# A change to a kernel

A Trainium2 kernel in Tile. Each change is traced through the code before it is run; then its result is given, and at the end why.

## The inputs

From the reference program:

~~~python
D_MODEL = 1024
BATCH = 1
SEQ = 1024
DEPTH = 1
DEC_BATCH = 8
DEC_SEQ = 16
PAST_LEN = 128
CHUNK = 64
LEFT_CHUNKS = 8
ATTN_REACH = LEFT_CHUNKS * CHUNK
N_HEADS_A = 8
HEAD_DIM_A = 64
D_A = N_HEADS_A * HEAD_DIM_A
REL_CLIP = 128
N_REL = 2 * REL_CLIP + 1
MLP_CHUNK = 128
N_GROUPS_B = 4
D_B = 512
GROUP_DIM_B = D_B // N_GROUPS_B
D_FF = ((8 * D_MODEL // 3 + 255) // 256) * 256
CONV_W = 3
N_BRANCH = 2
D_IN = 3 * D_A + 2 * D_B + N_BRANCH * D_MODEL
EPS = 1e-6
kernel_name = 'streaming_band_attn_spatial_gating_convffn'
_first_inputs = setup_inputs
_narrow_inputs = setup_inputs
~~~

The reference program's inputs, by name, type and shape:

~~~text
x_prompt: float32 [1, 1024, 1024]
x_sample: float32 [8, 16, 1024]
cache_attn_k: float32 [1, 8, 128, 8, 64]
cache_attn_v: float32 [1, 8, 128, 8, 64]
cache_ffn_conv: float32 [1, 8, 2, 2816]
c_prompt: float32 [1, 1024]
c_sample: float32 [8, 1024]
norm1_g: float32 [1, 1024]
norm2_g: float32 [1, 1024]
w_ada: float32 [1, 1024, 6144]
b_ada: float32 [1, 6144]
w_in: float32 [1, 1024, 4608]
q_norm_g: float32 [1, 64]
k_norm_g: float32 [1, 64]
rel_bias: float32 [1, 8, 257]
v_norm_g: float32 [1, 512]
w_spatial: float32 [1, 4, 128, 128]
b_spatial: float32 [1, 4, 128]
w_out_a: float32 [1, 512, 1024]
w_out_b: float32 [1, 512, 1024]
w_out: float32 [1, 1024, 1024]
w_ffn_in: float32 [1, 1024, 5632]
ffn_conv_w: float32 [1, 3, 2816]
ffn_conv_b: float32 [1, 2816]
w_ffn_out: float32 [1, 2816, 1024]
~~~

## The kernel

This version passes the check below. Parts that the changes do not touch are left out, as marked.

~~~python
from contextlib import ExitStack
from itertools import zip_longest
import concourse.bass as bass
import concourse.tile as tile
from concourse import mybir
from concourse._compat import with_exitstack
from concourse.masks import make_identity
F32 = mybir.dt.float32
F32R = mybir.dt.float32r
AF = mybir.ActivationFunctionType
ALU = mybir.AluOpType
AX = mybir.AxisListType
P = 128
D = 1024
KD = D // P
SEQ = 1024
NTP = SEQ // P
NT = NTP + 1
TOK = NT * P
CH = 384
NC = TOK // CH
QB = TOK // 4
DB, DS = 8, 16
H, DH = 8, 64
DA = H * DH
NPAIR = H // 2
NREL = 257
BAND = 640
DFF = 2816
NF = DFF // P
EPS = 1e-6
NEG = -1.0e30
@with_exitstack
def tile_layer(ctx: ExitStack, tc: tile.TileContext, io):
    nc = tc.nc
    pe, act, dve, pool, sp = nc.tensor, nc.scalar, nc.vector, nc.gpsimd, nc.sync
    ctx_h = ExitStack()
    const = ctx.enter_context(tc.tile_pool(name="const", bufs=1))
    xp = ctx.enter_context(tc.tile_pool(name="xp", bufs=1))
    wp = ctx.enter_context(tc.tile_pool(name="wp", bufs=9))
    wst = ctx.enter_context(tc.tile_pool(name="wst", bufs=5))
    slot = ctx.enter_context(tc.tile_pool(name="slot", bufs=14))
    psums = ctx.enter_context(ExitStack())
    banks = {}
    def psum_phase(mm, tp, s):
        psums.close()
        pl = psums.enter_context(tc.tile_pool(name=f"psum{mm}{tp}{s}", bufs=1, space=bass.MemoryType.PSUM))
        banks.update(pool=pl, mm=mm, tp=tp, s=s)
    psum_phase(3, 3, 1)
    dram = ctx.enter_context(tc.tile_pool(name="dram", bufs=1, space=bass.MemoryType.DRAM))
    def dap(t, off, ap):
        return bass.AP(tensor=t.tensor, offset=t.offset + off, ap=ap)
    def stile(n, name, dt=F32):
        t = slot.tile([P, 1152], dt, tag="s", name=name)
        return t[:, :n]
    def mmps(name, n=512):
        return banks["pool"].tile([P, 512], F32, tag="mm", name=name, bufs=banks["mm"])[:, :n]
    def tpps(name, n=512):
        return banks["pool"].tile([P, 512], F32, tag="tp", name=name, bufs=banks["tp"])[:, :n]
    def sps2(name):
        return banks["pool"].tile([P, 2, 512], F32, tag="s", name=name, bufs=banks["s"])
    def split(hi, lo, src, eng=None):
        act.activation(hi, src, AF.Copy)
        (eng or dve).tensor_tensor(lo, src, hi.bitcast(F32), ALU.subtract)
    def load_w(src, shape, name, eng=None):
        n = 1
        for s in shape:
            n *= s
        st = wst.tile([P, 512], F32, tag="wst", name=f"{name}s")
        dst = st[:, :n]
        if len(shape) == 2:
            dst = dst.rearrange("p (a b) -> p a b", a=shape[0])
        if len(shape) == 3:
            dst = dst.rearrange("p (c a b) -> p c a b", c=shape[0], a=shape[1])
            for i in range(shape[0]):
                sp.dma_start(dst[:, i], src[:, i])
        else:
            sp.dma_start(dst, src)
        w = wp.tile([P, 2, 512], F32R, tag="w", name=name)
        split(w[:, 0, :n], w[:, 1, :n], st[:, :n], eng)
        return w
    def mm3(ps, pairs):
        n = len(pairs)
        for i, (ah, al, bh, bl) in enumerate(pairs):
            pe.matmul(ps, lhsT=ah, rhs=bh, start=(i == 0), stop=False)
            pe.matmul(ps, lhsT=ah, rhs=bl, start=False, stop=False)
            pe.matmul(ps, lhsT=al, rhs=bh, start=False, stop=(i == n - 1))
    def mm_tok(ps, xT, w, t, n):
        c, o = divmod(t * P, CH)
        hi, lo = xT[0][c], xT[1][c]
        mm3(ps, [(hi[:, k, o:o + P], lo[:, k, o:o + P], w[k][:, 0, :n], w[k][:, 1, :n]) for k in range(len(w))])
    def mm_feat(ps, xT, w, o, c):
        hi, lo = xT[0][c], xT[1][c]
        mm3(ps, [(w[k][:, 0, o:o + P], w[k][:, 1, o:o + P], hi[:, k, :], lo[:, k, :]) for k in range(len(w))])
    def new_xT(name):
        return [[xp.tile([P, KD, CH], F32R, tag=f"x{a}{c}", name=f"{name}{a}{c}") for c in range(NC)] for a in range(2)]
    ident = const.tile([P, P], F32, name="ident")
    make_identity(nc, ident)
    mhalf = const.tile([P, 4], F32, name="mhalf")
    pool.memset(mhalf, -0.5)
    def rstd_of(ss, n, width, pl, name):
        r = pl.tile([P, n], F32, tag=f"rs{n}", name=name, bufs=3)
        pool.tensor_scalar(r, ss, 1.0 / width, EPS, ALU.mult, ALU.add)
        pool.tensor_tensor(r, r, mhalf[:, 0:n], ALU.pow)
        return r
    NPAR = 2 * KD + KD + KD + 4 * NF + 1
    parT = const.tile([P, P], F32, name="parT")
    G2 = const.tile([P, KD, 9], F32, name="G2")
    S2 = const.tile([P, KD, 9], F32, name="S2")
    ada_d = dram.tile([3, P, 512], F32, name="ada_d")
    mb_d = dram.tile([KD, P, TOK], F32, name="mb_d")
    ga_d = dram.tile([KD, P, TOK], F32, name="ga_d")
    x1_d = dram.tile([TOK, D], F32, name="x1_d")
    aT_d = [dram.tile([P, TOK], F32, name=f"aT_d{f}") for f in range(NF)]
    rel_d = dram.tile([H, 512], F32, name="rel_d")
    relx_d = dram.tile([H, P, 512], F32, name="relx_d")
    x_p = io["x_prompt"].rearrange("b s d -> (b s) d")
    x_s = io["x_sample"].rearrange("b s d -> (b s) d")
    def xrows(t):
        return x_p[t * P:(t + 1) * P, :] if t < NTP else x_s
    w_in = io["w_in"][0]
    w_ada = io["w_ada"][0]
    cond = ctx_h.enter_context(tc.tile_pool(name="cond", bufs=1))
    cT = cond.tile([P, KD, 32], F32, name="cT")
    bp = ctx_h.enter_context(tc.tile_pool(name="bp", bufs=1))
    G1 = bp.tile([P, KD, 9], F32, name="G1")
    S1 = bp.tile([P, KD, 9], F32, name="S1")
    craw = stile(D, "craw")
    parr = cond.tile([P, P], F32, name="parr")
# ... lines 130 to 132 left out
    def load_x(c):
        buf = xp.tile([P, 3, D], F32, tag=f"x{c}2", name=f"xin{c}") if c < 2 else None
        for t in range(3 * c, 3 * c + 3):
            xts[t] = stile(D, f"x{t}") if buf is None else buf[:, t - 3 * c, :]
            sp.dma_start(xts[t], xrows(t))
            little()
            yield
    small = []
    def little():
        if small:
            sp.dma_start(*small.pop(0))
    def feat_rows(t):
        return t.rearrange("o (f p) -> (o f) p", p=P)
# ... lines 146 to 148 left out
    for src, n in rowsrc:
# ... lines 150 to 153 left out
    def load_ada(q):
        for u in (0, 2, 1, 3):
            dst = stile(D, f"adaw0_{q}_{u}").rearrange("p (k n) -> p k n", k=4)
            c0 = (u // 2) * D + q * 256
            r0 = (u % 2) * 512
            sp.dma_start(dst, w_ada[r0:r0 + 512, c0:c0 + 256].rearrange("(k r) n -> r k n", k=4))
            little()
            ada_u[q, u] = dst
            yield
    def both(*gens):
        for _ in zip_longest(*gens):
            pass
    both(load_ada(0), load_x(0))
    def load_block(src, n0, n, name, nk=KD, eng=None):
        return [load_w(src[k * P:(k + 1) * P, n0:n0 + n], [n], f"{name}_{k}", eng) for k in range(nk)]
    def load_pairs(src, n0, name, nk=KD):
        w = []
        for k in range(0, nk, 2):
            t = load_w(src[k * P:(k + 2) * P, n0:n0 + 256].rearrange("(k r) n -> r k n", k=2), [2, 256], f"{name}_{k}")
            w += [t[:, :, 0:256], t[:, :, 256:512]]
        return w
# ... lines 175 to 177 left out
    ps = tpps("cps")
# ... lines 179 to 181 left out
    def normalise(xt, pl, jk, nm):
        ss = pl.tile([P, 1], F32, tag="ss", name=f"{nm}ss", bufs=4)
        act.activation(jk, xt, AF.Square, accum_out=ss)
        r = rstd_of(ss, 1, D, pl, f"{nm}r")
        dve.tensor_scalar(xt, xt, r, None, ALU.mult)
    def transpose_k(c, k, xs, nm):
        ps = tpps(f"{nm}ps{c}_{k}", CH)
        for i in range(3):
            pe.transpose(ps[:, i * P:(i + 1) * P], xs[i][:, k * P:(k + 1) * P], ident)
        return ps
    def modulate(xT, c, k, x, G, S, pl, nm, tag="modt", bufs=3):
        npr = CH if c < NC - 1 else CH - P
        t = pl.tile([P, CH], F32, tag=tag, name=f"{nm}t{c}_{k}", bufs=bufs)
        hi, lo = xT[0][c][:, k, :], xT[1][c][:, k, :]
# ... lines 196 to 221 left out
    def ada_T(sb, g):
        pst = tpps(f"adat{g}")
        for b in range(4):
            pe.transpose(pst[:, b * P:(b + 1) * P], sb[:, b * P:(b + 1) * P], ident)
        return pst.rearrange("p (b j r) -> p j b r", b=4, j=4)
    def bc9(v):
        return v.unsqueeze(2).to_broadcast([P, KD, 9])
    h1T = new_xT("h1T")
    wv = []
    NE = 5
    vbps = [mmps(f"vbps{t}") for t in range(3)]
    jps = sps2("jps").rearrange("p a b -> p (a b)")
    def mm_tok_k(ps, xT, w, t, k, n):
        c, o = divmod(t * P, CH)
        ah, al = xT[0][c][:, k, o:o + P], xT[1][c][:, k, o:o + P]
        pe.matmul(ps, lhsT=ah, rhs=w[:, 0, :n], start=(k == 0), stop=False)
        pe.matmul(ps, lhsT=ah, rhs=w[:, 1, :n], start=False, stop=False)
        pe.matmul(ps, lhsT=al, rhs=w[:, 0, :n], start=False, stop=(k == KD - 1))
    def vb_early(q, c):
        for k in (2 * q, 2 * q + 1):
            for t in range(3 * c, min(3 * c + 3, NE)):
                mm_tok_k(vbps[t], h1T, wv[k], t, k, 512)
    def load_wv(q):
        for k in (2 * q, 2 * q + 1):
            wv.append(load_w(w_in[k * P:(k + 1) * P, 2048:2560], [512], f"wv_{k}", pool))
    def ada_mm(q):
        ps = tpps(f"adaps0_{q}", P)
        for k in range(KD):
            for j in range(4):
                pe.matmul(ps[32 * j:32 * j + 32, :], lhsT=cT[:, k, :], rhs=ada_u[q, 2 * (j // 2) + k // 4][:, k % 4, (j % 2) * P:(j % 2 + 1) * P], start=(k == 0), stop=(k == KD - 1))
        return ps
    def shift_scale(q, ps):
        sb = bp.tile([P, P], F32, tag="adasb", name=f"adasb0_{q}", bufs=2)
        dve.tensor_copy(sb, ps)
        pst = tpps(f"adat0_{q}", P)
        pe.transpose(pst, sb, ident)
        pv = pst.rearrange("p (j r) -> p j r", j=4)
        qs = slice(2 * q, 2 * q + 2)
        def per_feature(v):
            return v[:, qs].unsqueeze(2).to_broadcast([P, 2, 9])
        dve.tensor_tensor(G1[:, qs, :], pv[:, 2:4, 0:9], per_feature(adab[:, KD:]), ALU.add)
        dve.tensor_tensor(G1[:, qs, :], G1[:, qs, :], per_feature(n1g), ALU.mult)
        dve.tensor_tensor(S1[:, qs, :], pv[:, 0:2, 0:9], per_feature(adab[:, 0:KD]), ALU.add)
    def modulate_q(c, q):
        for k in (2 * q, 2 * q + 1):
            modulate(h1T, c, k, xk[c][k], G1, S1, bp, "h1")
    xk = []
    ps0 = ada_mm(0)
    ps = tpps("parps")
# ... lines 271 to 278 left out
    qgc = const.tile([P, 1], F32, name="qgc")
# ... lines 280 to 334 left out
    if True:
        vg = bp.tile([P, 512], F32, name="vg")
        sp.dma_start(vg, dap(io["v_norm_g"], 0, [[0, P], [1, 512]]))
        bsp = bp.tile([P, 4, P], F32, name="bsp")
# ... lines 339 to 341 left out
        wsT = bp.tile([P, 4, P], F32, name="wsT")
        ps = tpps("wsps")
# ... lines 344 to 347 left out
        wss = bp.tile([P, 4, P], F32, name="wss")
# ... lines 349 to 352 left out
        def mix_tile(t, vn):
            ws = wsT if t < NTP else wss
            mp = tpps(f"mixps{t}")
            for g in range(4):
                pe.matmul(mp[:, g * P:(g + 1) * P], lhsT=vn[:, g * P:(g + 1) * P], rhs=ws[:, g, :], start=True, stop=True)
            for g in range(4):
                md, ms, bs = mix[g][:, t * P:(t + 1) * P], mp[:, g * P:(g + 1) * P], bsp[:, g, :]
                if t == NTP:
                    md, ms = md.rearrange("p (b s) -> p b s", b=DB), ms.rearrange("p (b s) -> p b s", b=DB)
                    bs = bsp[:, g, 0:DS].unsqueeze(1).to_broadcast([P, DB, DS])
                dve.tensor_tensor(md, ms, bs, ALU.add)
# ... lines 364 to 371 left out
        for t in range(NT):
# ... lines 373 to 377 left out
            gv = bp.tile([P, 512], F32, tag="gv", name=f"gv{t}", bufs=2)
            act.activation(gv, ps, AF.Gelu_apprx_tanh)
            vn = bp.tile([P, 512], F32, tag="vn", name=f"vn{t}", bufs=2)
            ss = bp.tile([P, 1], F32, tag="ss", name=f"vss{t}", bufs=4)
# ... lines 382 to 391 left out
        for g in range(4):
# ... lines 393 to 395 left out
            for c in range(NC):
# ... lines 397 to 399 left out
                u = bp.tile([P, 512], F32, tag="gv", name=f"u{g}_{c}", bufs=2)[:, :CH]
# ... lines 401 to 435 left out
        for _ in ada_steps:
# ... lines 437 to 439 left out
    with tc.tile_pool(name="atp", bufs=1) as atp:
        kg = atp.tile([P, DH], F32, name="kg")
# ... lines 442 to 447 left out
        def out_rows(new, cached, t, c0, n):
            if t < NTP:
                return io[new].rearrange("o b s h d -> (o b s) (h d)")[(t - 4) * P:(t - 3) * P, c0:c0 + n]
            return io[cached].rearrange("o b s h d -> (o b s) (h d)")[:, c0:c0 + n]
# ... lines 452 to 469 left out
        def project_qk(p):
# ... lines 471 to 476 left out
            ks[p] = kk
            def finish(t, qk):
                tp = mmps(f"qkt{p}_{t}")
                pe.transpose(tp[:, 0:P], qk[:, 0:P], ident)
                pe.transpose(tp[:, P:2 * P], qk[:, P:2 * P], ident)
                kt = tp[:, P:2 * P]
                made.add((p, t))
                if t == NTP:
                    act.activation(sqT[:, p, :], tp[:, 0:P], AF.Copy, scale=qgc)
                    dve.tensor_copy(skT[:, p, :], kt)
                    return
                ts_ = slice(t * P, (t + 1) * P)
                for e in range(2):
                    hs, os_ = halves(e)
                    act.activation(kk[e][hs, ts_], kt[hs], AF.Copy)
                    dve.tensor_tensor(kk[e][os_, ts_], kt[hs], kk[e][hs, ts_].bitcast(F32), ALU.subtract)
                assert p == 0 or (p - 1, t) in asked
                act.activation(qf[:, ts_], tp[:, 0:P], AF.Copy, scale=qgc)
            pend = []
            for t in range(NT):
                ps = mmps(f"qkps{p}_{t}", 2 * P)
                mm_tok(ps, h1T, w, t, 2 * P)
                qk = atp.tile([P, 2 * P], F32, tag="qk", name=f"qk{p}_{t}", bufs=3)
                act.activation(qk, ps, AF.Square)
                ss = atp.tile([P, 4], F32, tag="ss4", name=f"ss{p}_{t}", bufs=3)
# ... lines 502 to 515 left out
        def softmax_rows(s, ssum, m):
            dve.tensor_scalar(m, m, -1.0, None, ALU.mult)
            act.activation(s, s, AF.Exp, bias=m, accum_out=ssum)
            dve.reciprocal(ssum, ssum)
            dve.tensor_scalar(s, s, ssum, None, ALU.mult)
        def load_bias(p):
            bias = []
            for e in range(2):
                h = 2 * p + e
                b = atp.tile([P, BAND], F32, tag="bias", name=f"bias{h}", bufs=2)
                for i in range(2):
                    sp.dma_start(b[:, 192 * i:192 * (i + 1)], dap(rel_d, h * 512, [[0, P], [1, 192]]))
                sp.dma_start(b[:, 384:640], dap(relx_d, h * P * 512 + 254, [[511, P], [1, 256]]))
                pool.memset(b[0:64, 576:640], NEG)
                pool.memset(b[64:128, 0:64], NEG)
                bias.append(b)
            return bias
        def halves(e):
            return slice(64 * e, 64 * e + 64), slice(64 - 64 * e, 128 - 64 * e)
        qls = [atp.tile([P, 2, P], F32R, name=f"ql{i}") for i in range(2)]
        for ql in qls:
            pool.memset(ql.bitcast(F32), 0.0)
        def queries(p, t):
            qd = atp.tile([P, 2, P], F32R, tag="qd", name=f"qd{p}_{t}", bufs=2)
            ql = qls[t % 2]
            q = qf[:, t * P:(t + 1) * P]
            asked.add((p, t))
            act.activation(qd, q.unsqueeze(1).to_broadcast([P, 2, P]), AF.Copy)
            for e in range(2):
                hs, os_ = halves(e)
                pool.tensor_tensor(ql[hs, e, :], q[hs], qd[hs, e, :].bitcast(F32), ALU.subtract)
                dve.tensor_copy(qd[os_, e, :], q[hs])
            return qd, ql
        def attend(p, t, e, out):
# ... lines 550 to 556 left out
            L = min(BAND, (t + 1) * P)
# ... lines 558 to 568 left out
            s = atp.tile([P, BAND], F32, tag="sc", name=f"sc{p}_{t}_{e}", bufs=2)
            st = atp.tile([P, 4], F32, tag="st", name=f"st{p}_{t}_{e}", bufs=5)
# ... lines 571 to 573 left out
            pT = atp.tile([P, BAND], F32, tag="pT", name=f"pT{p}_{t}_{e}", bufs=3)
# ... lines 575 to 590 left out
        def sample_setup():
            qs = stile(DB * NPAIR * 32 + P, "qbd")
            bc, bn = qs[:, DB * NPAIR * 32:], atp.tile([P, DS], F32, name="bn")
# ... lines 594 to 603 left out
        def sample(b):
# ... lines 605 to 621 left out
            s = atp.tile([P, BAND], F32, tag="sc", name=f"ssc{b}", bufs=2)
            st = atp.tile([P, 4], F32, tag="st", name=f"sst{b}", bufs=5)
# ... lines 624 to 632 left out
            pT = atp.tile([P, BAND], F32, tag="pT", name=f"spT{b}", bufs=3)
# ... lines 634 to 640 left out
            ob = atp.tile([P, P], F32, tag="qk", name=f"sob{b}", bufs=3)
# ... lines 642 to 649 left out
        def gate_a(blk):
            wg = load_pairs(w_in, 2560 + 256 * blk, f"wga{blk}")
            for i in range(2):
                for c in range(NC):
                    ps = mmps(f"gaps{blk}_{i}_{c}", CH)
                    mm_feat(ps, h1T, wg, i * P, c)
                    g = wst.tile([P, 512], F32, tag="wst", name=f"ga{blk}_{i}_{c}")[:, :CH]
                    act.activation(g, ps, AF.Copy)
                    sp.dma_start(ga_d[2 * blk + i, :, c * CH:(c + 1) * CH], g)
                    yield
        for _ in project_v(0):
# ... lines 661 to 666 left out
        for _ in range(NT):
# ... lines 668 to 670 left out
        def rest(p):
            return [(qks[p], 0.3)] * 2
        def qk(p, n=NT):
            return [(qks[p], 2.7)] * n
        def gate(n):
            return [(gates, 3.9)] * n
# ... lines 677 to 681 left out
        live = []
        def step():
            for g in list(live):
                if next(g, live) is live:
                    live.remove(g)
# ... lines 687 to 706 left out
        while live:
            step()
    def gate_rows(g, j, gp, gs):
        base = (g * P + 32 * j) * 512
        sp.dma_start(gp, dap(ada_d, base, [[0, P], [1, 512]]))
        for b in range(DB):
            sp.dma_start(gs[DS * b:DS * (b + 1), :], dap(ada_d, base + (1 + b) * 512, [[0, DS], [1, 512]]))
# ... lines 714 to 716 left out
        hi, lo = stile(TOK, f"oah{p}", F32R), stile(TOK, f"oal{p}", F32R)
# ... lines 718 to 728 left out
    with tc.tile_pool(name="mp", bufs=1) as mp_:
        for j in range(KD):
# ... lines 731 to 737 left out
            for c in range(NC):
# ... lines 739 to 741 left out
                m = mp_.tile([P, CH], F32, tag="m", name=f"m{j}_{c}", bufs=3)
# ... lines 743 to 745 left out
    NV = 306
    def staged(name, n=512):
        return wst.tile([P, 512], F32, tag="wst", name=name)[:, :n]
    class Operands:
        def __init__(self, u):
            self.u, self.g, self.r = u, {}, {}
        def raws(self, names):
            for n in names:
                self.r[n] = stile(4 * QB, f"raw{n}{self.u}").rearrange("p (k n) -> p k n", k=4)
        def slots(self, names):
            for n in names:
                self.g[n] = [stile(4 * QB, f"op{n}{self.u}", F32R).rearrange("p (k n) -> p k n", k=4)]
        def chunks(self, c, names):
            ts = [xp.tile([P, 10, QB], F32R, tag=f"x{a}{c}", name=f"op{self.u}{a}{c}") for a in range(2)]
            for i, n in enumerate(names[:4]):
                self.g[n] = [ts[i // 2][:, 4 * (i % 2):4 * (i % 2) + 4, :]]
            self.g[names[4]] = [t[:, 8:10, :] for t in ts]
        def at(self, op, k):
            r = []
            for part in "hl":
                g = self.g[op + part]
                r.append(g[0][:, k, :] if len(g) == 1 else g[k // 2][:, k % 2, :])
            return r
        def sum(self, dst, x, y, op, a=0, b=QB):
            dve.tensor_tensor(*(self.r[n][:, :, a:b] for n in (dst, x, y)), op)
        def split(self, op, src):
            h, l, r = self.g[op + "h"], self.g[op + "l"], [self.r[src]]
            n = max(len(h), len(l))
            for i in range(n):
                hh, ll, rr = (g[i] if len(g) == n else g[0][:, 2 * i:2 * i + 2, :] for g in (h, l, r))
                act.activation(hh, rr, AF.Copy)
                dve.tensor_tensor(ll, rr, hh.bitcast(F32), ALU.subtract)
        def modulated(self, name, k, x, o, on_act=True):
            t = self.r[name][:, k % 4, o:o + x.shape[-1]]
            if on_act:
                act.activation(t, x, AF.Identity, bias=S2[:, k, 0:1], scale=G2[:, k, 0:1])
            else:
                dve.tensor_scalar(t, x, G2[:, k, 0:1], S2[:, k, 0:1], ALU.mult, ALU.add)
        def modulated_samples(self, name, h, x, o):
            t = self.r[name][:, :, o:o + P].rearrange("p k (b s) -> p k b s", b=DB)
            ks = slice(4 * h, 4 * h + 4)
            for v, src, op in ((G2, x.rearrange("p (k b s) -> p k b s", k=4, b=DB), ALU.mult), (S2, t, ALU.add)):
                dve.tensor_tensor(t, src, v[:, ks, 1:9].unsqueeze(3).to_broadcast([P, 4, DB, DS]), op)
    def x1_T(ts, k, nm):
        ps = tpps(f"h2ps{nm}_{k}", P * len(ts))
        for i, t in enumerate(ts):
            pe.transpose(ps[:, i * P:(i + 1) * P], x1[t][:, k * P:(k + 1) * P], ident)
        return ps
    opnd = [Operands(0), Operands(1)]
    RAWS = ["11", "12", "21", "22"]
    SUMS = {"S1": ("S1", "21", "22", ALU.add), "S3": ("21", "11", "21", ALU.subtract), "S2": ("11", "S1", "11", ALU.subtract), "S4": ("12", "12", "11", ALU.subtract)}
    HOME = {"A11": "11", "A12": "12", "A22": "22", "S1": "S1", "S3": "21", "S2": "11", "S4": "12"}
    def sums(o, names, a=0, b=QB):
        for n in names:
            o.sum(*SUMS[n], a, b)
    def low_slot(o, n):
        o.slots([n + "l"])
        o.split(n, HOME[n])
    ORDER = [NTP] + list(range(NTP))
    def transposed(t, h):
        ps = tpps(f"h2psT{t}_{h}")
        for i in range(4):
            pe.transpose(ps[:, i * P:(i + 1) * P], x1[t][:, (4 * h + i) * P:(4 * h + i + 1) * P], ident)
        return ps
# ... lines 810 to 885 left out
    nrm = ctx.enter_context(tc.tile_pool(name="nrm", bufs=1))
    glast = nrm.tile([P, 512], F32, name="glast")
    ccT = nrm.tile([P, 3, P], F32, name="ccT")
# ... lines 889 to 894 left out
    ps = tpps("ccps")
# ... lines 896 to 901 left out
    ow = g1pool.enter_context(tc.tile_pool(name="ow", bufs=1))
    g1p, g1s = (ow.tile([P, D], F32, name=n) for n in ("g1p", "g1s"))
    junk2 = ow.tile([P, D], mybir.dt.bfloat16, name="junk2")
# ... lines 905 to 910 left out
    def up_weights(f, W):
# ... lines 912 to 917 left out
        b11, b12, b21, b22 = raw[0, 0], raw[0, 1], raw[1, 0], raw[1, 1]
        def put(name, src):
            w = wp.tile([P, 2, 512], F32R, tag="w", name=f"w{name}_{f}")
            split(w[:, 0, :], w[:, 1, :], src)
            W[name] = w
# ... lines 923 to 930 left out
        t2 = staged(f"t2_{f}")
# ... lines 932 to 948 left out
    W = [{} for _ in range(NF)]
    ws = [up_weights(f, W[f]) for f in range(NF)]
    by_hand = ctx.enter_context(ExitStack())
    by_hand.enter_context(tc.manual_schedule(engines={pe.engine, act.engine, dve.engine}))
    passes = [(0, ORDER[:5]), (1, ORDER), (0, ORDER[5:])]
    def wo_tiles(blk, i, wo):
        for k in range(KD):
            wo.append(load_w(w_o[k * P:(k + 1) * P, 512 * blk:512 * (blk + 1)], [512], f"wo{i}_{k}"))
            yield
# ... lines 958 to 963 left out
    def spend(a, d):
        credit["act"] -= a
        credit["dve"] -= d
    def fill_in(e):
        while e is not None and min(credit.values()) > 0:
            t, scaled, a, d = e
            if not ((scaled_at.get(t, 1 << 20) <= step_n) if scaled else halves_done[t] == 2):
                break
            spend(a, d)
            e = next(fill, None)
        return e
    def scale_tile(t, ss):
        r = rstd_of(ss, 1, D, nrm, f"x1n{t}r")
        later.append((step_n + 3, lambda: dve.tensor_scalar(x1[t], x1[t], r, None, ALU.mult)))
        scaled_at[t] = step_n + 5
    def square_tile(t):
        ss = nrm.tile([P, 1], F32, tag="ss", name=f"x1n{t}ss", bufs=4)
        act.activation(junk2, x1[t], AF.Square, accum_out=ss)
        later.append((step_n + 1, lambda: scale_tile(t, ss)))
    def do_later():
        for e in [e for e in later if e[0] <= step_n]:
            later.remove(e)
            e[1]()
# ... lines 987 to 989 left out
    for _ in loads[0]:
        pass
    for i, (blk, tiles) in enumerate(passes):
        for t in tiles:
            bs = slice(512 * blk, 512 * (blk + 1))
            xr = ow.tile([P, 512], F32, tag="xr", name=f"xr{blk}_{t}", bufs=4)
# ... lines 996 to 999 left out
            for k in range(KD):
# ... lines 1001 to 1006 left out
                last = t == tiles[-1]
                if (last and (i < 2 or k in (1, 3, 5))) or (t == tiles[-2] and k == KD - 1):
                    if next(loads[i + 1], loads) is not loads:
                        spend(0.63, 0.69)
                do_later()
                if i != 1 or not last:
                    item = fill_in(item)
                if i == 2 and last:
                    for _ in fill:
                        pass
                    if k >= 3:
                        next(pair1)
            gt = g1p if t < NTP else g1s
            dve.tensor_tensor(x1[t][:, bs], ps, gt[:, bs], ALU.mult)
            (pool if i == 0 else dve).tensor_tensor(x1[t][:, bs], x1[t][:, bs], xr, ALU.add)
            spend(0.0, 0.7 if i == 0 else 1.4)
            halves_done[t] += 1
            if (i, t) == (2, 5):
                item = next(fill)
            if halves_done[t] == 2:
                spend(1.25, 0.75)
                sp.dma_start(x1_d[t * P:(t + 1) * P, :], x1[t])
                later.append((step_n + 2, lambda t=t: square_tile(t)))
    while len(later) != 1 or later[0][0] - step_n > 4 or len(scaled_at) < NT:
        step_n += 1
        do_later()
    g1pool.close()
    fp = ctx.enter_context(tc.tile_pool(name="fp", bufs=1))
    def vtile(name, n=QB):
        return fp.tile([P, NV], F32, tag="v", name=name, bufs=16)[:, :n]
    wfo = io["w_ffn_out"][0]
    glv = glast[:, 0:18 * NF].rearrange("p (r f) -> p f r", f=NF)
    def product(ps, u, op, w, begin):
        n = 0
        for k in range(4):
            hi, lo = opnd[u].at(op, k)
            ks = slice(k * P, (k + 1) * P)
            for wj, x in ((0, hi), (0, lo), (1, hi)):
                pe.matmul(ps, lhsT=w[:, wj, ks], rhs=x, start=(begin and n == 0), stop=(n == 11), skip_group_check=True)
                n += 1
    halo = [None]
    def gate_rows_in(f, c, fill):
# ... lines 1049 to 1051 left out
        else:
            pool.tensor_copy(gp[:, 0:2], halo[0])
        npr = QB - P if c == 0 else QB
        halo[0] = gp[:, npr:npr + 2]
        fill(gp[:, 2:2 + npr], QB - npr, QB)
        sg = None
        if c == 0:
# ... lines 1059 to 1065 left out
    def conv(f, c, gp, sg, npr):
        w0, w1, w2, bb = convw[:, 0, f:f + 1], convw[:, 1, f:f + 1], convw[:, 2, f:f + 1], convb[:, f:f + 1]
        gc = vtile(f"gc{f}_{c}")
        parts = [(gp[:, 0:npr], gp[:, 1:npr + 1], gp[:, 2:npr + 2], gc[:, QB - npr:])]
        if sg is not None:
            parts.append((sg[:, :, 0:16], sg[:, :, 1:17], sg[:, :, 2:18], gc[:, :P].rearrange("p (b s) -> p b s", b=DB)))
        for a0, a1, a2, g in parts:
            act.activation(g, a0, AF.Identity, bias=bb, scale=w0)
            dve.scalar_tensor_tensor(g, a1, w1, g, ALU.mult, ALU.add)
            dve.scalar_tensor_tensor(g, a2, w2, g, ALU.mult, ALU.add)
        act.activation(gc, gc, AF.Gelu_apprx_tanh)
        return gc
    def gated(f, c, gc, up):
        dve.tensor_tensor(gc, gc, up, ALU.mult)
        sp.dma_start(aT_d[f][:, c * QB:(c + 1) * QB], gc)
    def unit(f, u, W):
        ca, cb = 2 * u, 2 * u + 1
        X, Y, Z = (mmps(f"{n}{f}_{u}", QB) for n in "XYZ")
        product(X, u, "A11", W["B11"], True)
        x1c = vtile(f"x1c{f}_{u}")
        act.activation(x1c, X, AF.Copy)
        yield
        product(Y, u, "A12", W["B21"], True)
        def sum_in(dst, a, b):
            y, x = Y[:, a:b], x1c[:, a:b]
            if len(dst.shape) == 3:
                y, x = (v.rearrange("p (b s) -> p b s", b=DB) for v in (y, x))
            dve.tensor_tensor(dst, y, x, ALU.add)
        gca = conv(f, ca, *gate_rows_in(f, ca, sum_in))
        yield
        product(X, u, "S2", W["T2"], False)
        u2 = vtile(f"u2{f}_{u}")
        act.activation(u2, X, AF.Copy)
        yield
        product(Z, u, "S1", W["T1"], True)
        yield
        product(X, u, "S3", W["T3"], False)
        u3 = vtile(f"u3{f}_{u}")
        act.activation(u3, X, AF.Copy)
        upb = vtile(f"upb{f}_{u}")
        dve.tensor_tensor(upb, Z, u3, ALU.add)
        yield
        product(X, u, "A22", W["T4"], False)
        def copy_in(dst, a, b):
            src = X[:, a:b]
            if len(dst.shape) == 3:
                src = src.rearrange("p (b s) -> p b s", b=DB)
            act.activation(dst, src, AF.Copy)
        gcb = conv(f, cb, *gate_rows_in(f, cb, copy_in))
        gated(f, cb, gcb, upb)
        yield
        product(Z, u, "S4", W["B22"], False)
        dve.tensor_tensor(u2, Z, u2, ALU.add)
        gated(f, ca, gca, u2)
        yield
    def plain_unit(f, u, W):
        for c, ops in ((2 * u, ("A11", "A12")), (2 * u + 1, ("A21", "A22"))):
            for half in (1, 2):
                ps = mmps(f"plain{f}_{c}_{half}", QB)
                product(ps, u, ops[0], W[f"B1{half}"], True)
                yield
                product(ps, u, ops[1], W[f"B2{half}"], False)
                if half == 1:
                    gc = conv(f, c, *gate_rows_in(f, c, lambda dst, a, b: act.activation(dst, ps[:, a:b], AF.Copy)))
                else:
                    gated(f, c, gc, ps)
                yield
    def conv_rows():
        tp = tpps("glt")
        for i in range(4):
            pe.transpose(tp[:, i * P:(i + 1) * P], glast[:, i * P:(i + 1) * P], ident)
        glo = staged("glo").rearrange("p (i n) -> p i n", i=4)
        dve.tensor_copy(glo, tp.rearrange("p (i n) -> p i n", i=4))
        cp = io["o_cp"].rearrange("o b j (f p) -> (o b j f) p", p=P)
        cs_ = io["o_cs"].rearrange("o b j (f p) -> (o b j f) p", p=P)
        n0 = 2 * NF
        sp.dma_start(cp, glo[0:n0, 0, :])
        sp.dma_start(cs_[0:P - n0, :], glo[n0:P, 0, :])
        for i in range(1, 4):
            n = min(P, 18 * NF - i * P)
            sp.dma_start(cs_[i * P - n0:i * P - n0 + n, :], glo[0:n, i, :])
    def down_steps():
        for g in range(3):
            ts = ORDER[3 * g:3 * g + 3]
            acc, ops = {}, {}
            def weights(f):
                a = load_w(aT_d[f][:, g * CH:(g + 1) * CH], [CH], f"a{g}_{f}")
                w = [load_w(wfo[f * P:(f + 1) * P, hf * 512:(hf + 1) * 512], [512], f"wfo{g}_{f}_{hf}") for hf in range(2)]
                ops[f] = a, w
            def step(f, t, hf):
                a, w = ops[f]
                o = slice(ts.index(t) * P, (ts.index(t) + 1) * P)
                if f == 0:
                    acc[t, hf] = mmps(f"fops{t}_{hf}")
                for i, (x, y) in enumerate(((0, 0), (0, 1), (1, 0))):
                    pe.matmul(acc[t, hf], lhsT=a[:, x, o], rhs=w[hf][:, y, :], start=(f == 0 and i == 0), stop=(f == NF - 1 and i == 2))
            weights(0)
            weights(1)
            for f in range(NF - 2):
                if f and f < NF - 3:
                    weights(f + 1)
                for t in ts:
                    for hf in range(2):
                        step(f, t, hf)
                        if g == 0 and f == 0:
                            yield
                if g == 0 and f == 3:
                    conv_rows()
                    g2p, g2s = stile(D, "g2p"), stile(D, "g2s")
                    for j in range(2):
                        gate_rows(2, 2 + j, g2p[:, 512 * j:512 * (j + 1)], g2s[:, 512 * j:512 * (j + 1)])
            for f in (NF - 2, NF - 1):
                weights(f)
            with tc.manual_schedule(engines={pe.engine}):
                for t in ts:
                    xr = stile(D, f"x1r{t}")
                    sp.dma_start(xr, x1_d[t * P:(t + 1) * P, :])
                    y = stile(D, f"y{t}")
                    gt = g2p if t < NTP else g2s
                    dst = io["o_yp"].rearrange("b s d -> (b s) d")[t * P:(t + 1) * P, :] if t < NTP else io["o_ys"].rearrange("b s d -> (b s) d")
                    for hf in range(2):
                        for f in (NF - 2, NF - 1):
                            step(f, t, hf)
                        n = 2 if t == ORDER[-1] and hf == 1 else 1
                        for i in range(n):
                            hs = slice(512 * hf + i * 512 // n, 512 * hf + (i + 1) * 512 // n)
                            dve.tensor_tensor(y[:, hs], acc[t, hf][:, i * 512 // n:(i + 1) * 512 // n], gt[:, hs], ALU.mult)
                            dve.tensor_tensor(y[:, hs], y[:, hs], xr[:, hs], ALU.add)
                            sp.dma_start(dst[:, hs], y[:, hs])
    prev = None
    for f in range(NF):
        nxt = ws[f + 1] if f + 1 < NF else iter(())
        for u in range(2):
            plain = (f, u) == (0, 1)
            g = plain_unit(f, u, W[f]) if plain else unit(f, u, W[f])
            for i in range(8 if plain else 5):
                next(g)
                if prev is not None and i < 2:
                    next(prev)
                if f == 0:
                    next(pair1)
                    if (u, i) == (0, 0):
                        later.pop()[1]()
                    if u == 0:
                        next(ws[0], None)
                if f == 1 and u == 0 and i < 3:
                    next(ws[1], None)
                if (u == 1 and i in (1, 5, 6, 7)) if f == 0 else u == 1 or i >= 3:
                    next(nxt, None)
                if (f, u) == (NF - 1, 1) and i >= 2:
                    next(down)
            prev = None if plain else g
        if f == 0:
            for _ in pair1:
                pass
            by_hand.close()
        if f == NF - 2:
            down = down_steps()
    for _ in range(2):
        next(prev)
        next(down)
    for _ in down:
        pass
_INS = ["x_prompt", "x_sample", "cache_attn_k", "cache_attn_v", "cache_ffn_conv", "c_prompt", "c_sample",
        "norm1_g", "norm2_g", "w_ada", "b_ada", "w_in", "q_norm_g", "k_norm_g", "rel_bias", "v_norm_g",
        "w_spatial", "b_spatial", "w_out_a", "w_out_b", "w_out", "w_ffn_in", "ffn_conv_w", "ffn_conv_b", "w_ffn_out"]
_OUTS = [("o_yp", (1, 1024, 1024)), ("o_ys", (8, 16, 1024)), ("o_kp", (1, 1, 512, 8, 64)), ("o_vp", (1, 1, 512, 8, 64)),
         ("o_cp", (1, 1, 2, 2816)), ("o_ks", (1, 8, 16, 8, 64)), ("o_vs", (1, 8, 16, 8, 64)),
         ("o_spv", (1, 8, 16, 4, 128)), ("o_cs", (1, 8, 2, 2816))]
def kernel(**inputs):
    import numpy as _np
    import concourse.bacc as _bacc
    from concourse.bass_utils import run_bass_kernel_spmd as _run
    nc = _bacc.Bacc("TRN2", target_bir_lowering=False, num_devices=1)
    arrays, io = {}, {}
    for name in _INS:
        a = _np.ascontiguousarray(inputs[name])
        arrays[f"in_{name}_dram"] = a
        io[name] = nc.dram_tensor(f"in_{name}_dram", a.shape, mybir.dt.from_np(a.dtype), kind="ExternalInput").ap()
    for name, shape in _OUTS:
        io[name] = nc.dram_tensor(f"{name}_dram", shape, F32, kind="ExternalOutput").ap()
    with tile.TileContext(nc, schedule_with_timeline_sim=True) as tc:
        tile_layer(tc, io)
    r = _run(nc, [arrays], core_ids=[0])
    return tuple(r.results[0][f"{name}_dram"] for name, _ in _OUTS)
~~~

## The check

Each version is built for the chip and then run in the instruction-level simulator with its race detector on. The run must end, and the outputs must be finite and agree with the reference within bounds. A version can fail by a data race, a semaphore race, a deadlock, NaN or inf, wrong values, a read of memory that it has not written, or a refusal by the build. The simulator fills memory that was never written with NaN and refuses most reads of bytes that still belong to an earlier tile. Tile gives a tile its slot at its first write; tiles of one tag take their slots in the order in which the code first writes them, while other ready work may be reordered; a deadlock over slots is found when the kernel is built. The race detector takes semaphore waits and drains, with what follows from them, as order. Queue order serves between TensorE's matmuls and transposes, except in the row-tile case below; on another engine it does not order a compute instruction's write after an earlier compute instruction's read, whatever the distance. It also counts as data races, when nothing orders them, two engines on one PSUM bank and 32-partition quadrant, reads included; two matmuls from different row tiles of one tiling mode into one bank and quadrant; and two Pool instructions in which different Q7 cores both read or both write the same 16 partitions, the cores being counted from each operand's start partition. A wait on an engine's compute instruction covers its earlier compute instructions. Most reads of SBUF or PSUM bytes last written under another tensor's name are refused, padding included.

## Change 1, to the kernel above

~~~diff
--- before.py
+++ after.py
@@ -111,7 +111,10 @@
     mb_d = dram.tile([KD, P, TOK], F32, name="mb_d")
     ga_d = dram.tile([KD, P, TOK], F32, name="ga_d")
     x1_d = dram.tile([TOK, D], F32, name="x1_d")
-    aT_d = [dram.tile([P, TOK], F32, name=f"aT_d{f}") for f in range(NF)]
+    aT_d = [dram.tile([P, SEQ], F32, name=f"aT_d{f}") for f in range(NF)]
+    NK = NF // 2
+    t1_d = [dram.tile([P, 512], F32, name=f"t1_d{k}") for k in range(NK)]
+    t2_d = [dram.tile([P, 512], F32, name=f"t2_d{k}") for k in range(NK)]
     rel_d = dram.tile([H, 512], F32, name="rel_d")
     relx_d = dram.tile([H, P, 512], F32, name="relx_d")
     x_p = io["x_prompt"].rearrange("b s d -> (b s) d")
@@ -1031,7 +1034,8 @@
         step_n += 1
         do_later()
     g1pool.close()
-    fp = ctx.enter_context(tc.tile_pool(name="fp", bufs=1))
+    ffn = ctx.enter_context(ExitStack())
+    fp = ffn.enter_context(tc.tile_pool(name="fp", bufs=1))
     def vtile(name, n=QB):
         return fp.tile([P, NV], F32, tag="v", name=name, bufs=16)[:, :n]
     wfo = io["w_ffn_out"][0]
@@ -1077,7 +1081,25 @@
         return gc
     def gated(f, c, gc, up):
         dve.tensor_tensor(gc, gc, up, ALU.mult)
-        sp.dma_start(aT_d[f][:, c * QB:(c + 1) * QB], gc)
+        if c == 0:
+            asT[f] = fp.tile([P, 2, P], F32R, tag="as", name=f"as{f}", bufs=2)
+            split(asT[f][:, 0, :], asT[f][:, 1, :], gc[:, :P])
+            gc = gc[:, P:]
+        sp.dma_start(aT_d[f][:, max(c * QB - P, 0):(c + 1) * QB - P], gc)
+    asT, acc_s, raw_s = {}, [], {}
+    def sample_down(f, hf):
+        if f == 0:
+            acc_s.append(tpps(f"sm{hf}"))
+        st = staged(f"ws{f}_{hf}")
+        sp.dma_start(st, wfo[f * P:(f + 1) * P, hf * 512:(hf + 1) * 512])
+        w = wp.tile([P, 2, 512], F32R, tag="w", name=f"wsm{f}_{hf}")
+        split(w[:, 0, :], w[:, 1, :], st)
+        raw_s[hf] = st
+        for i, (x, y) in enumerate(((0, 0), (0, 1), (1, 0))):
+            pe.matmul(acc_s[hf], lhsT=asT[f][:, x, :], rhs=w[:, y, :], start=(f == 0 and i == 0), stop=(f == NF - 1 and i == 2), skip_group_check=True)
+        if hf and f < NK:
+            pool.tensor_tensor(st, st, raw_s[0], ALU.subtract)
+            sp.dma_start(t1_d[f], st)
     def unit(f, u, W):
         ca, cb = 2 * u, 2 * u + 1
         X, Y, Z = (mmps(f"{n}{f}_{u}", QB) for n in "XYZ")
@@ -1144,54 +1166,145 @@
         for i in range(1, 4):
             n = min(P, 18 * NF - i * P)
             sp.dma_start(cs_[i * P - n0:i * P - n0 + n, :], glo[0:n, i, :])
-    def down_steps():
-        for g in range(3):
-            ts = ORDER[3 * g:3 * g + 3]
-            acc, ops = {}, {}
-            def weights(f):
-                a = load_w(aT_d[f][:, g * CH:(g + 1) * CH], [CH], f"a{g}_{f}")
-                w = [load_w(wfo[f * P:(f + 1) * P, hf * 512:(hf + 1) * 512], [512], f"wfo{g}_{f}_{hf}") for hf in range(2)]
-                ops[f] = a, w
-            def step(f, t, hf):
-                a, w = ops[f]
-                o = slice(ts.index(t) * P, (ts.index(t) + 1) * P)
-                if f == 0:
-                    acc[t, hf] = mmps(f"fops{t}_{hf}")
-                for i, (x, y) in enumerate(((0, 0), (0, 1), (1, 0))):
-                    pe.matmul(acc[t, hf], lhsT=a[:, x, o], rhs=w[hf][:, y, :], start=(f == 0 and i == 0), stop=(f == NF - 1 and i == 2))
-            weights(0)
-            weights(1)
-            for f in range(NF - 2):
-                if f and f < NF - 3:
-                    weights(f + 1)
-                for t in ts:
-                    for hf in range(2):
-                        step(f, t, hf)
-                        if g == 0 and f == 0:
-                            yield
-                if g == 0 and f == 3:
-                    conv_rows()
-                    g2p, g2s = stile(D, "g2p"), stile(D, "g2s")
-                    for j in range(2):
-                        gate_rows(2, 2 + j, g2p[:, 512 * j:512 * (j + 1)], g2s[:, 512 * j:512 * (j + 1)])
-            for f in (NF - 2, NF - 1):
-                weights(f)
-            with tc.manual_schedule(engines={pe.engine}):
-                for t in ts:
-                    xr = stile(D, f"x1r{t}")
-                    sp.dma_start(xr, x1_d[t * P:(t + 1) * P, :])
-                    y = stile(D, f"y{t}")
-                    gt = g2p if t < NTP else g2s
-                    dst = io["o_yp"].rearrange("b s d -> (b s) d")[t * P:(t + 1) * P, :] if t < NTP else io["o_ys"].rearrange("b s d -> (b s) d")
-                    for hf in range(2):
-                        for f in (NF - 2, NF - 1):
-                            step(f, t, hf)
-                        n = 2 if t == ORDER[-1] and hf == 1 else 1
-                        for i in range(n):
-                            hs = slice(512 * hf + i * 512 // n, 512 * hf + (i + 1) * 512 // n)
-                            dve.tensor_tensor(y[:, hs], acc[t, hf][:, i * 512 // n:(i + 1) * 512 // n], gt[:, hs], ALU.mult)
-                            dve.tensor_tensor(y[:, hs], y[:, hs], xr[:, hs], ALU.add)
-                            sp.dma_start(dst[:, hs], y[:, hs])
+    KINDS = [("A11", "B11"), ("A12", "B21"), ("S2", "T2"), ("S1", "T1"), ("S3", "T3"), ("A22", "T4"), ("S4", "B22")]
+    def down():
+        dn = ctx.enter_context(tc.tile_pool(name="dn", bufs=1))
+        g2p, g2s = (dn.tile([P, D], F32, name=n) for n in ("g2p", "g2s"))
+        xs = [xp.tile([P, 3, SEQ], F32, tag=f"x{a}{c}", name=f"ar{c}{a}") for c in range(NC) for a in range(2)]
+        rows = [xs[f // 3][:, f % 3, :] if f < 18 else stile(SEQ, f"ar{f}") for f in range(NF)]
+        s1 = [stile(SEQ, f"ar_s{i}") for i in range((NK + 1) // 2)]
+        kept = {n: [stile(SEQ, f"{n}{i}") for i in range(2)] for n in ("c", "u")}
+        def keep(n, i):
+            return kept[n][i // 2][:, 512 * (i % 2):512 * (i % 2 + 1)]
+        def block(n, k):
+            if n == "S1":
+                return s1[k // 2][:, 512 * (k % 2):512 * (k % 2 + 1)]
+            return rows[k + (NK if n[1] == "2" else 0)][:, 512 * (n[0] == "2"):512 * (n[0] == "2") + 512]
+        def load_a(n, k):
+            f = k + (NK if n[1] == "2" else 0)
+            c = 512 * (n[0] == "2")
+            sp.dma_start(block(n, k), aT_d[f][:, c:c + 512])
+        HOMES = {"A11": "11", "A12": "12", "A22": "22", "S1": "S1", "S2": "11", "S3": "21", "S4": "12"}
+        ops, X, Z = {}, [], []
+        def weight_rows(n, k):
+            f = k + (NK if n[0] == "2" else 0)
+            c = 512 * (n[1] == "2")
+            return wfo[f * P:(f + 1) * P, c:c + 512]
+        def get(src, nm, second=False):
+            t = dn.tile([P, 512], F32, tag="sub", name=nm, bufs=3) if second else staged(nm)
+            sp.dma_start(t, src)
+            return t
+        def prepare(j, k):
+            A, B = KINDS[j]
+            if j == 0:
+                load_a("11", k)
+                load_a("12", k)
+            if j == 1:
+                load_a("21", k)
+                load_a("22", k)
+            if B[0] == "B":
+                t = get(weight_rows(B[1:], k), f"d{B}_{k}")
+            elif B == "T1":
+                t = get(t1_d[k], f"d{B}_{k}")
+            else:
+                x, y = {"T2": (weight_rows("22", k), t1_d[k]), "T3": (weight_rows("22", k), weight_rows("12", k)), "T4": (weight_rows("21", k), t2_d[k])}[B]
+                t, t2 = get(x, f"d{B}_{k}"), get(y, f"d{B}y_{k}", True)
+                pool.tensor_tensor(t, t, t2, ALU.subtract)
+                if B == "T2":
+                    sp.dma_start(t2_d[k], t)
+            w = wp.tile([P, 2, 512], F32R, tag="w", name=f"dw{j}_{k}")
+            split(w[:, 0, :], w[:, 1, :], t)
+            b11, b12, b21, b22, bs1 = (block(n, k) for n in ("11", "12", "21", "22", "S1"))
+            if j == 1:
+                pool.tensor_tensor(bs1, b21, b22, ALU.add)
+            if A == "S2":
+                dve.tensor_tensor(b11, bs1, b11, ALU.subtract)
+            if A == "S3":
+                dve.tensor_tensor(b21, b22, b11, ALU.subtract)
+            if A == "S4":
+                dve.tensor_tensor(b12, b12, b11, ALU.subtract)
+            a = wp.tile([P, 2, 512], F32R, tag="w", name=f"da{j}_{k}")
+            split(a[:, 0, :], a[:, 1, :], block(HOMES[A], k))
+            ops[j, k] = a, w
+        def x1_rows(t, hf):
+            r = dn.tile([P, 512], F32, tag="x1r", name=f"x1r{t}_{hf}", bufs=3)
+            sp.dma_start(r, x1_d[t * P:(t + 1) * P, 512 * hf:512 * (hf + 1)])
+            return r
+        def y_rows(t):
+            return io["o_yp"].rearrange("b s d -> (b s) d")[t * P:(t + 1) * P, :] if t < NTP else io["o_ys"].rearrange("b s d -> (b s) d")
+        def finish(j, i):
+            lo, hi = slice(0, 512), slice(512, 1024)
+            c, u = keep("c", i), keep("u", i)
+            if j == 0:
+                act.activation(c, X[i], AF.Copy)
+            if j == 1:
+                r = x1_rows(i, 0)
+                dve.tensor_tensor(c, Z[i], c, ALU.add)
+                dve.tensor_tensor(c, c, g2p[:, lo], ALU.mult)
+                pool.tensor_tensor(c, c, r, ALU.add)
+                sp.dma_start(y_rows(i)[:, lo], c)
+            if j == 2:
+                r = x1_rows(i, 1)
+                act.activation(u, X[i], AF.Copy)
+                pool.tensor_tensor(u, u, g2p[:, hi], ALU.mult)
+                pool.tensor_tensor(u, u, r, ALU.add)
+            if j == 4:
+                r = x1_rows(i + 4, 1)
+                act.activation(c, X[i], AF.Copy)
+                dve.tensor_tensor(c, Z[i], c, ALU.add)
+                dve.tensor_tensor(c, c, g2p[:, hi], ALU.mult)
+                pool.tensor_tensor(c, c, r, ALU.add)
+                sp.dma_start(y_rows(i + 4)[:, hi], c)
+            if j == 5:
+                r = x1_rows(i + 4, 0)
+                dve.tensor_tensor(c, X[i], g2p[:, lo], ALU.mult)
+                dve.tensor_tensor(c, c, r, ALU.add)
+                sp.dma_start(y_rows(i + 4)[:, lo], c)
+            if j == 6:
+                n = 2 if i == 3 else 1
+                for p in range(n):
+                    a, b = 512 * p // n, 512 * (p + 1) // n
+                    dve.tensor_tensor(c[:, a:b], Z[i][:, a:b], g2p[:, 512 + a:512 + b], ALU.mult)
+                    dve.tensor_tensor(c[:, a:b], c[:, a:b], u[:, a:b], ALU.add)
+                    sp.dma_start(y_rows(i)[:, 512 + a:512 + b], c[:, a:b])
+        def multiply(j, k, i):
+            a, w = ops[j, k]
+            ps = (X if j in (0, 2, 4, 5) else Z)[i]
+            o = slice(i * P, (i + 1) * P)
+            for n, (x, y) in enumerate(((0, 0), (0, 1), (1, 0))):
+                pe.matmul(ps, lhsT=a[:, x, o], rhs=w[:, y, :], start=(j in (0, 1, 3) and k == n == 0), stop=(k == NK - 1 and n == 2), skip_group_check=True)
+            if k == NK - 1:
+                finish(j, i)
+        def samples_out():
+            for j in range(2):
+                gate_rows(2, 2 + j, g2p[:, 512 * j:512 * (j + 1)], g2s[:, 512 * j:512 * (j + 1)])
+            for hf in range(2):
+                cs = slice(512 * hf, 512 * (hf + 1))
+                r, y = x1_rows(NTP, hf), keep("u", hf)
+                dve.tensor_tensor(y, acc_s[hf], g2s[:, cs], ALU.mult)
+                dve.tensor_tensor(y, y, r, ALU.add)
+                sp.dma_start(y_rows(NTP)[:, cs], y)
+        steps = [(j, k) for j in range(len(KINDS)) for k in range(NK)]
+        AHEAD, TAIL = 3, 4
+        for e in steps[:AHEAD]:
+            prepare(*e)
+        X += [mmps(f"dX{i}") for i in range(4)]
+        for n, (j, k) in enumerate(steps[:-TAIL]):
+            if n + AHEAD < len(steps):
+                prepare(*steps[n + AHEAD])
+            if (j, k) == (1, 0):
+                Z += [mmps(f"dZ{i}") for i in range(2)] + [tpps(f"dZ{i}") for i in range(2, 4)]
+            for i in range(4):
+                multiply(j, k, i)
+            if n == 1:
+                samples_out()
+            if n == 3:
+                conv_rows()
+        prepare(*steps[-1])
+        with tc.manual_schedule(engines={pe.engine}):
+            for i in range(4):
+                for e in steps[-TAIL:]:
+                    multiply(*e, i)
     prev = None
     for f in range(NF):
         nxt = ws[f + 1] if f + 1 < NF else iter(())
@@ -1212,20 +1325,19 @@
                     next(ws[1], None)
                 if (u == 1 and i in (1, 5, 6, 7)) if f == 0 else u == 1 or i >= 3:
                     next(nxt, None)
-                if (f, u) == (NF - 1, 1) and i >= 2:
-                    next(down)
+                if f and u == 0 and i in (2, 3):
+                    sample_down(f - 1, i - 2)
             prev = None if plain else g
         if f == 0:
             for _ in pair1:
                 pass
             by_hand.close()
-        if f == NF - 2:
-            down = down_steps()
-    for _ in range(2):
-        next(prev)
-        next(down)
-    for _ in down:
+    for _ in prev:
         pass
+    for hf in range(2):
+        sample_down(NF - 1, hf)
+    ffn.close()
+    down()
 _INS = ["x_prompt", "x_sample", "cache_attn_k", "cache_attn_v", "cache_ffn_conv", "c_prompt", "c_sample",
         "norm1_g", "norm2_g", "w_ada", "b_ada", "w_in", "q_norm_g", "k_norm_g", "rel_bias", "v_norm_g",
         "w_spatial", "b_spatial", "w_out_a", "w_out_b", "w_out", "w_ffn_in", "ffn_conv_w", "ffn_conv_b", "w_ffn_out"]
~~~

### Trace

1. Diff by hunk.
 - DRAM: `aT_d` becomes [P, 1024]; `t1_d` and `t2_d` are added, 11 tiles of [P, 512] each.
 - `fp` moves into the closable stack `ffn`.
 - `gated` diverts the 128 sample columns at c == 0 into `asT[f]` (tag "as", bufs 2).
 - `sample_down` adds two accumulators of tag "tp", one tile of tag "wst" and one of tag "w" per call, three matmuls, and a Pool subtraction into `t1_d`.
 - `down_steps` is replaced by `down`: a seven-product block multiply with pool `dn`, the six `xp` tags, 14 `stile` tiles, four "mm" X banks, and Z on two "mm" and two "tp".
 - The main loop calls `sample_down(f - 1, i - 2)` at u == 0, i = 2, 3. The tail drains `prev`, makes the last two calls, closes `ffn` and runs `down()`.

2. `gated` indices. c = 0 writes columns 0:160 from `gc[:, P:]`, 288-128 = 160 wide. c = 1 writes 160:448, c = 2 writes 448:736, c = 3 writes 736:1024. The row is fully covered, so every `load_a` reads written DRAM.

3. Does the block algebra hold? T1 = B12-B11 comes from `st - raw_s[0]`. T2 = B22-T1, T3 = B22-B12, and the fourth operand is B21-T2, the negative of the usual T4, so C21 is a sum.
 `b11` becomes S2 = A21+A22-A11. Then `b22 - b11` gives A11-A21, and `b12 - b11` gives A12-S2.
 X runs U1, U2, U3, C21; Z runs A12·B21, then P5, then P5+P3. `finish` forms C11 at j=1, U2 at j=2, C22 at j=4, C21 at j=5, C12 at j=6. The results match.

4. PSUM flags. `start` is true at k = n = 0 for j = 0, 1, 3 only. X continues at j = 2, 4, 5 with its bits still set, because ScalarE and VectorE reads leave them alone (the Trainium skill's "PSUM — Partial Sum Buffer"). Each accumulator has its own bank, so no other group clears its bits. The reads in `finish` use the same tile as the later matmuls, so Tile orders them.

5. Banks. The removed code held six "mm" accumulators at once, so mm is at least 6. X (4) plus two Z fit. `samples_out` at n = 1 ends the "tp" accumulators before "glt" at n = 3 and before Z at n = 11. The last `psum_phase` call is not printed; two "tp" banks are assumed.

6. `down` slots. Rows 18..21 take 4, `s1` 6 and `kept` 4: 14 of 14, and no other `stile` follows. Each `xp` tile is 3·1024·4 = 12288 bytes, equal to 8·384·4. Tag "w": three steps prepared ahead plus the current one make 8 of 9; the tail of four steps also holds 8.

7. Space in bytes.
 - xp 6·12288 = 73728, wp 9·4096 = 36864, wst 5·2048 = 10240, slot 14·4608 = 64512: 185344.
 - Printed `const`: ident 512, parT 512, G2 288, S2 288, mhalf 32, qgc 32: 1664.
 - `nrm`: 2048+1536, plus padded ss 128 and rs1 96: 3808.
 - `fp`: 16·1248 = 19968 padded, plus "as" 2·1024 = 2048: 22016.
 - Sum 212832 against about 208 KiB, which is almost all of it. `dn` takes 8192+6144+6144 = 20480, which is less.
 It fits on the printed tiles; unseen small tiles could break it.

8. Tag "w" in the unit loop. The seven `KINDS` weights of one f are live. `ws[f+1]` is stepped 2+5 = 7 times per f, which suits one `put` per step. At i = 2 the sample tile is the eighth. At i = 3 one new weight and the second sample tile make 9. Its matmuls need only `asT[f-1]`, written by `prev` at (f-1, 1), i = 1. This tag does not block.

9. Tag "wst", 5 slots. Who holds them at f = 1, u = 0?
 At i = 2, `sample_down(0, 0)` runs `st = staged(...)` and `raw_s[hf] = st`. That tile cannot be released after its split, because the call with hf = 1 reads it: `pool.tensor_tensor(st, st, raw_s[0], ALU.subtract)`. One slot is held across i = 2 to 3.
 At i = 3 `next(nxt, None)` comes first and starts `up_weights(2)`, which forms `raw[0, 0] ... raw[1, 1]`. Then `sample_down(0, 1)` asks for its own `st`.

10. Are the four raws in "wst"? Their allocation is in an omitted line. Capacity narrows it.
 - `put` splits each into [P, 512], so each is 2048 bytes.
 - `slot`: 7 operands × hi/lo × 2 units = 28 tiles. `chunks` places 5 names on each of 3 c, so 15, leaving 13 of 14 slots; one slot of 1152 floats cannot hold 2048.
 - `wp`: seven weights leave two slots, which must take the next f's.
 - A further 8 KiB in `nrm` exceeds step 7's sum.
 This leaves "wst", where 4 raws plus `t3` make exactly 5.

11. Can a raw be released before `t3` is first written? T2 = B22-T1 needs B12, B11 and B22. T3 reads B12 and B22 before T1 = B12-B11 overwrites B12, T4 needs B21 minus T2, and T1 is still to be put. All four are therefore live until `t3` exists.
 First writes of the tag run in order: st(hf 0), raw ×4, st(hf 1), t3, t2. Five slots are taken when st(hf 1) is due. st(hf 0) waits for the Pool subtraction, which waits for st(hf 1). The raws wait for steps from `t3` on, and `t3` stands behind st(hf 1) in the tag. The cycle is closed, and no reordering of other ready work frees a slot.

12. Extent. The guard `if hf and f < NK` makes this hold for sample f = 0..10, and the first trip, f = 0, already meets it. From f = 11 on, st(hf 0) would be free after its split. Before the change no "wst" tile outlived a call between generator steps here, which is consistent with the old code fitting.

13. Engine legality. GpSimd only touches SBUF (`st`, `u`, `c`, block rows); PSUM is read by `act` and `dve`. `dve.tensor_tensor(c, Z[i], c, ...)` has one PSUM input. `asT` is written by ScalarE and VectorE before the matmuls.

14. Weighing. Algebra, DRAM coverage, accumulation flags and the "w" count hold. The space sum closes narrowly. The cycle over the five "wst" slots needs six live tiles on every schedule; one unseen link is where the raws live, and the capacity counts point to "wst". The forecast is a slot deadlock found when the kernel is built, with a shortage of SBUF as the lesser alternative.

Verdict before the run: it deadlocks (chance of passing: 27 in 100).

### Result

The version deadlocked.

~~~text
DeadlockException: Deadlock detected!
Tile ar00_15951 (needed by I-15971, InstDMACopy from kernel.py::1186) is waiting for a slot of tag 'x00' of pool 'xp' (bufs=1); all of that tag's slots are held by op000_8985.
Tile ws0_1_9877 (needed by I-9878, InstDMACopy from kernel.py::1094) is waiting for a slot of tag 'wst' of pool 'wst' (bufs=5); all of that tag's slots are held by b2_00_9865, b2_01_9867, b2_10_9869, b2_11_9871, ws0_0_9845.
If the tiles on a line above must be live at the same time, raise bufs= for their tag or give some of them another tag.
  line 1359, in kernel: with tile.TileContext(nc, schedule_with_timeline_sim=True) as tc:
~~~

## Trying a fix

Steps 9 to 11 found this fault: `ws0_1` waits while `ws0_0` and the raws `b2_00` to `b2_11` hold all 5 "wst" slots. A repair must write both sample tiles before the raws. The "x00" line, `ar00` behind `op000`, is likely its consequence.

~~~diff
--- before.py
+++ after.py
@@ -1324,8 +1324,8 @@
                 if f == 1 and u == 0 and i < 3:
                     next(ws[1], None)
+                if f and u == 0 and i in (2, 3):
+                    sample_down(f - 1, i - 2)
                 if (u == 1 and i in (1, 5, 6, 7)) if f == 0 else u == 1 or i >= 3:
                     next(nxt, None)
-                if f and u == 0 and i in (2, 3):
-                    sample_down(f - 1, i - 2)
             prev = None if plain else g
         if f == 0:
~~~

Both sample tiles now take "wst" slots before `up_weights(f + 1)` starts, so the Pool subtraction can free `ws0_0`, and the raws and `t2` then fit in turn. Tag "w" still peaks at 7 + 2 = 9, and no space is added. The remaining risk is a fault that the deadlock hid in `down`: the slot hand-over from `op000`, the printed space margin or the block products. On the count these hold, so a pass is more likely than not. Chance of passing: 70 in 100.

The patched version passed the check.

The run confirms the order of the two blocks, for the check and not on a chip: the fault is cured and nothing hidden in `down` stops the build. Both `sample_down` calls keep their steps, so no part of the change is given up. "A repair must write both sample tiles before the raws" is too strong: loading the first half's rows again for the subtraction, into a tile of another tag with a free slot, would also break the cycle. In a "wst" slot that copy would not help, since the four raws, the copy and `ws0_1` would be six tiles at once.

## Why change 1 failed

The check's rule decides: slots of one tag go out at first write, in code order, so a tile held until a later tile of its tag exists needs every tile written between them to fit or be freed. Before the change, the printed product loop put no "wst" tile of its own among those of `up_weights`. That the raws wait for `t3` rests on left-out lines.

On a chip. The build stops while the instructions are being ordered, so no program exists and nothing reaches a chip.

The trace in hindsight. The forecast was right, and steps 9 to 11 decided it.

Step 12 is false in "no "wst" tile outlived a call between generator steps here". The message shows the raws of `up_weights` still held after `next(nxt, None)` has returned, and that generator was already stepped so before the change.

Step 10 placed the raws by elimination, because their allocation is left out; the message confirms tag "wst". Step 11's account of when the raws are released also rests on left-out lines. Step 5 assumed two "tp" banks, and step 7 summed only printed tiles; the patched version builds with the same pools, which settles that both suffice.

To carry over. When a change keeps a tile of a shared tag live across two calls, list the tag's first writes between those calls, including those of interleaved generators, and compare tiles held plus the one requested with `bufs`.
